# A change to a kernel

A Trainium2 kernel in raw Bass. Each change is traced through the code before it is run; then its result is given, and at the end why.

## The inputs

From the reference program:

~~~python
D_MODEL = 1024
BATCH = 1
SEQ = 512
DEPTH = 1
CHUNK = 64
Q_BLOCK = 128
HEAD_DIM = 64
N_HEADS_SPARSE = 8
N_HEADS_SB = 8
W_SPARSE = N_HEADS_SPARSE * HEAD_DIM
W_SB = N_HEADS_SB * HEAD_DIM
N_IDX_HEADS = 8
IDX_DIM = 64
INDEX_TOPK = 256
N_BUCKETS = 32
MAX_DISTANCE = 128
D_FF = -(-8 * D_MODEL // (3 * 256)) * 256
RMS_EPS = 1e-6
IN_SIZES = (W_SPARSE, W_SPARSE, W_SPARSE,
            N_IDX_HEADS * IDX_DIM, IDX_DIM, N_IDX_HEADS,
            W_SB, W_SB, W_SB,
            D_MODEL, D_MODEL)
IN_WIDTH = sum(IN_SIZES)
kernel_name = 'hybrid_dsa_stickbreaking_block'
_drawn_inputs = setup_inputs
def setup_inputs(seed: int = 0) -> dict:
    key = jax.random.key(seed)
    ks = jax.random.split(key, 16)
    f32 = jnp.float32
    def w(k, shape, fan_in):
        return jax.random.normal(k, shape, f32) * fan_in ** -0.5
    def gain(k):
        return 1.0 + 0.05 * jax.random.normal(k, (DEPTH, D_MODEL), f32)
    return {
        'x': jax.random.normal(ks[0], (BATCH, SEQ, D_MODEL), f32),
        'w_in': w(ks[1], (DEPTH, D_MODEL, IN_WIDTH), D_MODEL),
        'w_branch_sparse': w(ks[2], (DEPTH, W_SPARSE, D_MODEL), W_SPARSE),
        'w_branch_sb': w(ks[3], (DEPTH, W_SB, D_MODEL), W_SB),
        'w_out': w(ks[4], (DEPTH, D_MODEL, D_MODEL), D_MODEL),
        'w_gate_up': w(ks[5], (DEPTH, D_MODEL, 2 * D_FF), D_MODEL),
        'w_down': w(ks[6], (DEPTH, D_FF, D_MODEL), D_FF),
        'g_pre_mix': gain(ks[7]),
        'g_post_mix': gain(ks[8]),
        'g_pre_ffn': gain(ks[9]),
        'g_post_ffn': gain(ks[10]),
        'rel_bias': 0.5 * jax.random.normal(ks[11], (N_BUCKETS, N_HEADS_SPARSE), f32),
    }
def setup_inputs(seed=0):
    import zlib
    import numpy as np
    out = dict(_drawn_inputs(seed))
    spreads = {}
    factors = {}
    for name, (base, spread) in spreads.items():
        noise = np.random.default_rng([zlib.crc32(name.encode()), seed]).standard_normal(out[name].shape)
        drawn = base * np.exp(spread * noise) if base else spread * noise
        out[name] = __import__('jax').numpy.asarray(drawn.astype(out[name].dtype))
    for name, factor in factors.items():
        out[name] = (out[name] * factor).astype(out[name].dtype)
    return out
~~~

## The kernel

This version passes the check below. Parts that the changes do not touch are left out, as marked.

~~~python
import math
from contextlib import ExitStack
import numpy as np
import concourse.bass as bass
from concourse import mybir
F32 = mybir.dt.float32
F32R = mybir.dt.float32r
ACT = mybir.ActivationFunctionType
ALU = mybir.AluOpType
P = 128
D, S = 1024, 512
KC = D // P
TB = S // P
HD = 64
HEADS = 8
PAIRS = HEADS // 2
CHUNK = 64
TOPK = min(256, S // 4)
FF = -(-8 * D // (3 * 256)) * 256
# ... lines 20 to 25 stand in the diff
COL_QB = COL_KI + HD + HEADS
COL_KB, COL_VB = COL_QB + W, COL_QB + 2 * W
COL_GA = COL_QB + 3 * W
COL_GB = COL_GA + D
KW = HD + HEADS
# ... lines 31 to 36 left out
T_GA = T_QKA + 2 * PAIRS
T_GB = T_GA + KC
# ... lines 39 to 45 stand in the diff
ALL = 2 * HEADS
FILL = T_BR - T_FILL
GATES = T_GA - T_FILL
READ = PAIRS + 2
LAST = 4
# ... lines 51 to 57 left out
SHARE = 256
def fill_range(i, part):
    first = FIRST_FILL + i * sum(STEPS) + sum(STEPS[:part])
# ... lines 61 to 63 left out
def t5_bucket(rel):
    half = BUCKETS // 2
# ... lines 66 to 81 left out
def build(nc, first, gain_cols, first_kw, x, w_in, w_branch_sparse, w_branch_sb, w_out, w_gate_up, w_down,
          g_pre_mix, g_post_mix, g_pre_ffn, g_post_ffn, rel_bias, out):
    ctx = ExitStack()
    def sem(name):
        return ctx.enter_context(nc.semaphore(name))
    top = [0]
    def sb(name, cols, dt=F32, rows=P):
        shape = [rows] + (list(cols) if isinstance(cols, (list, tuple)) else [cols])
        t = nc.alloc_sbuf_tensor_at(name, shape, dt, offset=base + top[0])
        top[0] += -(-int(np.prod(shape[1:])) * 4 // 32) * 32
        return t
    base = -(-nc.sbuf_base // 512) * 512
    h_hi, h_lo = sb("h_hi", [KC, S], F32R), sb("h_lo", [KC, S], F32R)
    raw = sb("raw", [4, 1024])
    w_hi_at = top[0]
    w_hi, w_lo = sb("w_hi", [2, 1024], F32R), sb("w_lo", [2, 1024], F32R)
    ident = sb("ident", P)
    rel_in_rows = sb("rel_in_rows", HEADS, rows=BUCKETS)
    sumsq, var, std, rstd = (sb(n, 4 * TB + 1) for n in ("sumsq", "var", "std", "rstd"))
# ... lines 101 to 104 left out
    rel_far = sb("rel_far", 1, rows=HEADS)
    g_cols = sb("g_cols", KC)
    eps = sb("eps", 1)
    top[0] = zone1 = -(-top[0] // 512) * 512
# ... lines 109 to 113 left out
    zone2 = top[0]
# ... lines 115 to 123 left out
    end = top[0]
    top[0] = zone2
# ... lines 126 to 131 left out
    top[0] = zone2
    wi_t = sb("wi_t", S)
    r_row = sb("r_row", S)
    top[0] = ki_at
    x_square = sb("x_square", D)
    top[0] = w_hi_at
    warm, ones = sb("warm", P), sb("ones", P, F32R)
    r_hi, r_lo = sb("r_hi", TB, F32R), sb("r_lo", TB)
    top[0] = w_hi_at + 4 * D
    kw_raw = sb("kw_raw", [KC, KW])
    top[0] = w_hi_at + 4 * 2 * D
    wq_raw = sb("wq_raw", [RING, S])
    assert top[0] <= w_hi_at + 4 * 4 * D
    top[0] = zone2 - 4 * TRI
    kw_hi, kw_lo = sb("kw_hi", [KC, KW], F32R), sb("kw_lo", [KC, KW], F32R)
    assert top[0] <= zone2
    top[0] = zone1
# ... lines 149 to 152 left out
    top[0] = after_xg
    wv_hi, wv_lo = sb("wv_hi", [LAST, 1024], F32R), sb("wv_lo", [LAST, 1024], F32R)
    top[0] = heads_out
    wq_hi, wq_lo = sb("wq_hi", [KC, S], F32R), sb("wq_lo", [KC, S], F32R)
    top[0] = heads_out
    relu_buf = sb("relu_buf", [2, TRI])
    top[0] = heads_out
    keep_buf = sb("keep_buf", TRI)
    top[0] = heads_out + 4 * KC * S
    ends = sb("ends", TRI)
    top[0] = zone1
    wo_hi, wo_lo = sb("wo_hi", [LAST, D], F32R), sb("wo_lo", [LAST, D], F32R)
    wu_hi, wu_lo = sb("wu_hi", [2, D], F32R), sb("wu_lo", [2, D], F32R)
    top[0] = zone1
# ... lines 167 to 181 stand in the diff
    def bank(b, cols=512):
        return ps[:, b, 0:cols]
# ... lines 184 to 190 left out
    f_dram = nc.dram_tensor("f_dram", (HEADS, 384), F32, kind="Internal").ap()
    f_copies = nc.dram_tensor("f_copies", (HEADS, P, 384), F32, kind="Internal").ap()
# ... lines 193 to 204 stand in the diff
        "xg_hi_done", "xg_lo_done", "wq_hi_early_done", "wq_hi_done", "wq_lo_done")
    chunk_done, qi_rest_done = sems("chunk_done", "qi_rest_done")
    g_mix_in, g_ffn_in, g_out_in, wsb_in = sems("g_mix_in", "g_ffn_in", "g_out_in", "wsb_in")
    f_out, stored, toep_in = sem("f_out"), sem("stored"), sems("toep_in0", "toep_in1")
    raw_in, w_hi_done, w_lo_done, tile_done = sems("raw_in", "w_hi_done", "w_lo_done", "tile_done")
# ... lines 210 to 222 stand in the diff
    round_max, round_replaced, mask_done, far_masked = sems("round_max", "round_replaced", "mask_done", "far_masked")
    v_done, va_kept, vb_kept = sems("v_done", "va_kept", "vb_kept")
    qk_hi_done, q_lo_done, k_lo_done = sems("qk_hi_done", "q_lo_done", "k_lo_done")
    v_hi_done, v_lo_done, scores_done = sems("v_hi_done", "v_lo_done", "scores_done")
    out_done, o_hi_done, o_lo_done = sems("out_done", "o_hi_done", "o_lo_done")
    att_rest_done, att_out_done = sems("att_rest_done", "att_out_done")
    ends_done, keep_done, beta_done, scan_done = sems("ends_done", "keep_done", "beta_done", "scan_done")
    a_hi_done, a_lo_done = sems("a_hi_done", "a_lo_done")
    bias_mask_done, logits_done, neg_max_done, exp_done = sems("bias_mask_done", "logits_done", "neg_max_done", "exp_done")
    p_inv_done, probs_done, probs_turned = sems("p_inv_done", "probs_done", "probs_turned")
# ... lines 233 to 238 stand in the diff
    wup = w_gate_up[0].rearrange("(c p) n -> p c n", p=P)
    wbr = [w_branch_sparse[0].rearrange("(c p) n -> p c n", p=P),
           w_branch_sb[0].rearrange("(c p) n -> p c n", p=P)]
    block = ctx.enter_context(nc.Block())
    def at(i, n=1):
        return bass.ds(i, n)
    @block.sync
    def _(sp):
# ... lines 247 to 265 left out
        def pair(d, j, src, first=None):
            if not isinstance(d, int) or d >= 2:
                sp.wait_ge(w_lo_done, (d - 1) * 2)
            if not isinstance(d, int) or d >= 1:
                sp.wait_ge(raw_in, d * 32)
            if first:
                first(d, j)
            for u in range(2):
                dst, s = src(raw[:, at((d % 2) * 2 + u), :], j, u)
                sp.dma_start(dst, s).then_inc(raw_in, 16)
        def cols(w, first, step_j, step_u):
            def src(dst, j, u):
                return dst.rearrange("p o (c n) -> p (o c) n", c=KC), w[:, :, at(first + j * step_j + u * step_u, P)]
            return src
        def loop(first_tile, n, src):
            with sp.Fori(0, n) as j:
                pair(j + first_tile // 2, j, src)
        heads_b = cols(win, COL_QB, P, W)
        pair(T_QKB // 2, 0, heads_b)
        def v_rows(dst, j, u):
            d2 = dst.rearrange("p o (s n) -> p (o s) n", s=2)
            rows = w_in[0][at((2 * j + u) * P, P), :]
# ... lines 288 to 334 left out
        def rows(w):
            def src(dst, j, u):
                return dst.rearrange("p o n -> p (o n)"), w[at((2 * j + u) * P, P), :]
            return src
        for j in range(KC // 2):
            pair(T_OUT // 2 + j, j, rows(w_out[0]))
            if j < 2:
                sp.wait_ge(m_lo_done, 1)
                for t in (2 * j, 2 * j + 1):
                    sp.dma_start(x1[:, t, :], x_rows[:, t, :]).then_inc(x1_in[t], 16)
            if j == 2:
# ... lines 346 to 357 stand in the diff
        for n in range(2):
            sp.wait_ge(y_done[1], 2 + n)
            if n:
                sp.wait_ge(y_done[0], 3)
            half = slice(n * 512, (n + 1) * 512)
# ... lines 363 to 365 left out
    def _(pe):
        mm = nc.tensor.matmul
# ... lines 368 to 370 left out
        def chunk_mms(acc, slot, c, first, last, a_hi_, a_lo_, hi=w_hi, lo=w_lo):
# ... lines 372 to 376 left out
        def proj_part(acc, slot, c0, c1, hi=w_hi, lo=w_lo):
# ... lines 378 to 380 left out
        def proj_blocks(i, t0, t1):
            hi, lo = (w_hi, w_lo) if i < 2 else (wu_hi, wu_lo)
# ... lines 383 to 386 left out
        def token_block(t, slot, act_hi_, act_lo_, first, last, hi=w_hi, lo=w_lo):
# ... lines 388 to 392 left out
        def token_tile(slot, act_hi_, act_lo_, first, last, order=range(TB), before=None, signal=None,
                       hi=w_hi, lo=w_lo):
            for i, t in enumerate(order):
                if before:
                    before(i)
                ins = token_block(t, slot, act_hi_, act_lo_, first, last, hi, lo)
                if signal is not None and i < TB - 1:
                    ins.then_inc(signal, 1)
            return ins
# ... lines 402 to 408 left out
        def block_by_block(end, hi, lo, acts, ready, before=None, lead=LAST, blocks=TB):
# ... lines 410 to 427 left out
        def first_part(tile, u, t0, t1):
            if t0 == 0:
                weights(tile + u)
            pe.wait_ge(h_lo_done, t1)
# ... lines 432 to 438 stand in the diff
            for j in range(PAIRS):
                if first and j == PAIRS // 2:
                    pe.wait_ge(wq_hi_early_done, 1)
                ins = mm(bank(j), w[:, c, j * P:(j + 1) * P], act[:, c, :], start=first, stop=last)
# ... lines 443 to 449 stand in the diff
                mm(bank(7), ones[:, :], diag_lo, start=False, stop=True).then_inc(r_spread, 1)
# ... lines 451 to 468 left out
        for c in range(KC):
            acc = ps[0:KW, 6, :]
# ... lines 471 to 474 left out
        def indexer_scores(h):
# ... lines 476 to 487 left out
            for b in (3, 2, 1):
                n, rows = (b + 1) * P, slice(b * P, (b + 1) * P)
# ... lines 490 to 617 left out
        for c in range(KC // 2):
            pe.wait_ge(m_lo_done, c + 1)
            weights(T_OUT + c)
            token_tile(c % 2, m_hi[:, c, :], m_lo[:, c, :], c == 0, False,
                       order=(0, 2, 1, 3) if c == 0 else range(TB),
                       before=out_banks if c == 0 else None).then_inc(tile_done, 1)
# ... lines 624 to 634 left out
        def up(j):
            for u in range(2):
                for g in range(2):
                    weights(T_UP + 4 * j + 2 * u + g)
# ... lines 639 to 659 stand in the diff
                down(j * 2 + u, u, False)
        block_by_block(T_END, wd_hi, wd_lo, [(h_hi[:, i, :], h_lo[:, i, :]) for i in range(LAST)],
                       lambda i: activations(FC - LAST + i), lead=2, blocks=TB - 1)
        block_in_halves(TB - 1, wd_hi, wd_lo, [(h_hi[:, i, :], h_lo[:, i, :]) for i in range(LAST)])
# ... lines 664 to 674 stand in the diff
        def split_qk(i):
            g, h = i // 2, i % 2
            r = slice(HD * h, HD * h + HD)
# ... lines 678 to 692 left out
        def square(k, t, src, dst):
            run(dst, src, ACT.Square, accum_out=sumsq[:, k * TB + t:k * TB + t + 1]).then_inc(squared[k], 1)
# ... lines 695 to 723 left out
        sc.sem_inc(acc_free, PAIRS)
        sc.wait_ge(g_cols_in, 16)
        round_x(0)
# ... lines 727 to 733 stand in the diff
        for c in range(TB + 1, KC):
            round_x(c)
# ... lines 736 to 756 left out
        def split_value(c):
            hi, _, slot = value_slot(c)
# ... lines 759 to 842 left out
        def gate(slot):
# ... lines 844 to 881 left out
        split(T_OUT // 2 + 1, 1)
        for c in range(KC // 2, KC):
            sc.wait_ge(raw_in, (T_OUT + c) // 2 * 32 + 32)
            sc.wait_ge(m_lo_done, KC)
# ... lines 886 to 897 stand in the diff
        nc.scalar.preload_act_table(ACT.Sqrt)
        def square_out(t):
            square_sum(1, t, T_OUT + KC, 0)
# ... lines 901 to 921 left out
        second_norm(2)
        second_norm(3)
# ... lines 924 to 938 stand in the diff
            run(w_hi[:, u, :], raw[:, (T_UP + u) % 4, :], ACT.Copy).then_inc(w_hi_done, 1)
            if u == 0:
# ... lines 941 to 954 stand in the diff
            c = FC - LAST + i
            sc.wait_ge(raw_in, (T_DOWN + c) // 2 * 32 + 32)
            run(wd_hi[:, i, :], raw[:, (T_DOWN + c) % 4, :], ACT.Copy).then_inc(w_hi_done, 1)
# ... lines 958 to 964 stand in the diff
                sc.wait_ge(block_done, 2 * (TB - 1) + 1)
            else:
                sc.wait_ge(tile_done, T_END - LAST + 1)
            k = 4 * TB - 1 + n
            run(silu[:, n, :], bank(2 * TB - 2 + n), ACT.Square, accum_out=sumsq[:, k:k + 1]).then_inc(squared[3], 1)
        k = 4 * TB - 1
        sc.wait_ge(half_var, 1)
        sc.wait_ge(squared[3], TB + 1)
# ... lines 973 to 979 stand in the diff
        sub = ALU.subtract
        nc.gpsimd.memset(ones[:, :].bitcast(F32), 1.0).then_inc(const, 1)
        nc.gpsimd.memset(ident[:, :], 0.0).then_inc(const_gp, 1)
# ... lines 983 to 991 stand in the diff
            gp.wait_ge(w_lo_done, tiles)
            gp.wait_ge(q_lo_done, i + 2)
            gp.wait_ge(qk_hi_done, 3 * i + 1)
            nc.gpsimd.tensor_tensor(q_lo[r, h, :], proj[r, 2 * g, :], q_twice[r, h, :], sub).then_inc(q_lo_done, 1)
# ... lines 996 to 1031 left out
        def bias_part(first_run, end_run):
            for b, first, last in runs[first_run:end_run]:
                ins = nc.gpsimd.tensor_scalar(f_bias[:, first:last], rel_t[:, b:b + 1].to_broadcast([HEADS, last - first]),
                                              1.0, None, ALU.mult)
            return ins
# ... lines 1037 to 1043 stand in the diff
        gp.wait_ge(wq_lo_done, KC)
        nc.gpsimd.tensor_tensor(kw_lo[:, :, :], kw_raw[:, :, :], kw_hi[:, :, :], sub).then_inc(kw_lo_done, 1)
# ... lines 1046 to 1054 left out
        def split_value(c):
            hi, lo, slot = value_slot(c)
# ... lines 1057 to 1085 left out
        def split_fill(k):
            hi, lo, slot = fill_slot(k)
# ... lines 1088 to 1098 left out
        for i in range(ALL):
            first, end = fill_range(i, 0)
# ... lines 1101 to 1125 left out
        split(T_UP // 2, 0)
        split(T_UP // 2, 1)
        for u in range(2):
            gp.wait_ge(w_hi_done, T_UP + u + 3)
# ... lines 1130 to 1138 stand in the diff
            gp.wait_ge(w_hi_done, t + 1)
# ... lines 1140 to 1149 stand in the diff
        sub = ALU.subtract
        def inverse(k, t):
            i = slice(k * TB + t, k * TB + t + 1)
# ... lines 1153 to 1155 left out
        def scale_rows(k, t, dst, src, gain):
            inverse(k, t)
            stt(dst, src, rstd[:, k * TB + t:k * TB + t + 1], gain, ALU.mult, ALU.mult).then_inc(x_normed, 1)
        def rest_turned(t):
            ve.wait_ge(h_hi_done, t + 1)
# ... lines 1161 to 1168 stand in the diff
            stt(xg_lo[:, c, :], x_t[:, c, :], g_cols[:, c:c + 1], xg_hi[:, c, :], ALU.mult, sub).then_inc(xg_lo_done, 1)
        def make_h(c):
            if c >= 2:
                ve.wait_ge(xh_lo_done, c - 1)
            stt(bank(4 + c % 2), x_t[:, c, :], g_cols[:, c:c + 1], bank(7), ALU.mult, ALU.mult).then_inc(xh_made, 1)
        def rest_h(c):
            ve.wait_ge(xh_hi_done, c + 1)
            tt(h_lo[:, c, :], bank(4 + c % 2), h_hi[:, c, :], sub).then_inc(xh_lo_done, 1)
# ... lines 1177 to 1184 stand in the diff
            tt(qi_lo[:, t, :], bank(t), qi_hi[:, t, :], sub).then_inc(qi_rest_done, 1)
        def round_wq(c):
            ve.wait_ge(wq_in[c], 16)
            half = 0 if c else W // 2
# ... lines 1189 to 1198 left out
        rest_x(TB)
        ve.wait_ge(ident_turned, 1)
# ... lines 1201 to 1213 stand in the diff
        ve.wait_ge(r_spread, 1)
# ... lines 1215 to 1383 left out
        def two_banks(t):
            return ps[:, 2 * t:2 * t + 2, :].rearrange("p b n -> p (b n)")
        def scale_sum(dst, norm, t, gain):
            inverse(norm, t)
            stt(dst, two_banks(t), rstd[:, norm * TB + t:norm * TB + t + 1], gain[:, :],
                ALU.mult, ALU.mult).then_inc(y_normed, 1)
# ... lines 1390 to 1417 left out
        def up(j):
            for u in range(2):
                ve.wait_ge(silu_done, j * 2 + (u + 1))
                ve.wait_ge(tile_done, j * 4 + (T_UP + 2 * u + 2))
                tt(act[:, at(j * 2 + u), :], silu[:, at(u), :], ps[:, 2 * u + 1:2 * u + 2, :], ALU.mult).then_inc(act_done, 1)
        def rest_act(j):
# ... lines 1424 to 1433 stand in the diff
            c = FC - LAST + i
            ve.wait_ge(d_hi_done, c + 1)
# ... lines 1436 to 1445 stand in the diff
        tt(bank(2 * t), bank(2 * t), g_out_row[:, halves[0]], ALU.mult).then_inc(y_normed, 1)
        ts(var[:, i:i + 1], sumsq[:, i:i + 1], 1.0 / D, EPS, ALU.mult, ALU.add).then_inc(half_var, 1)
        ve.wait_ge(squared[3], TB + 1)
        tt(bank(2 * t + 1), bank(2 * t + 1), g_out_row[:, halves[1]], ALU.mult).then_inc(y_normed, 1)
        inverse(3, t)
        ve.wait_ge(y_normed, 2 * TB + 1)
        for n, cols in enumerate((512, 512 - SHARE)):
            if n:
                ve.wait_ge(share_scaled, 1)
            part = slice(n * 512, n * 512 + cols)
# ... lines 1456 to 1459 left out
def kernel(**inputs):
# ... lines 1461 to 1468 left out
    for name, a in laid.items():
        arrays[f"in_{name}"] = np.ascontiguousarray(a)
        args.append(nc.dram_tensor(f"in_{name}", a.shape, F32, kind="ExternalInput").ap())
    for name in _INS:
        a = np.ascontiguousarray(inputs[name])
        arrays[f"in_{name}"] = a
        args.append(nc.dram_tensor(f"in_{name}", a.shape, mybir.dt.from_np(a.dtype), kind="ExternalInput").ap())
    args.append(nc.dram_tensor("out", (1, S, D), F32, kind="ExternalOutput").ap())
    build(nc, *args)
    return run_bass_kernel_spmd(nc, [arrays], core_ids=[0]).results[0]["out"]
~~~

## The check

Each version is built for the chip and then run in the instruction-level simulator with its race detector on. The run must end, and the outputs must be finite and agree with the reference within bounds. A version can fail by a data race, a semaphore race, a deadlock, NaN or inf, wrong values, a read of memory that it has not written, or a refusal by the build. The simulator fills memory that was never written with NaN and refuses most reads of bytes that still belong to an earlier tile. The race detector takes semaphore waits and drains, with what follows from them, as order. Queue order serves between TensorE's matmuls and transposes, except in the row-tile case below; on another engine it does not order a compute instruction's write after an earlier compute instruction's read, whatever the distance. It also counts as data races, when nothing orders them, two engines on one PSUM bank and 32-partition quadrant, reads included; two matmuls from different row tiles of one tiling mode into one bank and quadrant; and two Pool instructions in which different Q7 cores both read or both write the same 16 partitions, the cores being counted from each operand's start partition. A wait on an engine's compute instruction covers its earlier compute instructions. Most reads of SBUF or PSUM bytes last written under another tensor's name are refused, padding included.

## Change 1, to the kernel above

~~~diff
--- before.py
+++ after.py
@@ -20,6 +20,9 @@
 FC = FF // P
 EPS = 1e-6
 BUCKETS, MAX_DISTANCE = 32, 128
+HALF = S // 2
+Q = KC // 2 * P
+SEVENS = FC - 4
 W = HEADS * HD
 COL_QA, COL_KA, COL_VA, COL_QI = 0, W, 2 * W, 3 * W
 COL_KI = 4 * W
@@ -39,7 +42,8 @@
 T_BR = T_GB + KC
 T_OUT = T_BR + KC
 T_UP = T_OUT + KC
-T_DOWN = T_UP + 2 * FC
+PLAIN = 4
+T_DOWN = T_UP + 2 * PLAIN
 T_END = T_DOWN + FC
 PACK = {4: 0, 3: 512, 1: 896, 2: 1024}
 TRI = 1280
@@ -167,15 +171,49 @@
     wd_hi, wd_lo = sb("wd_hi", [LAST, D], F32R), sb("wd_lo", [LAST, D], F32R)
     top[0] = zone1
     act = sb("act", [FC, S])
-    d_hi, d_lo = sb("d_hi", [2, S], F32R), sb("d_lo", [2, S], F32R)
-    silu = sb("silu", [2, S])
+    sets_at = top[0]
+    top[0] = sets_at + 4 * 3 * D
     y_buf = sb("y_buf", [TB, D])
-    g_mix_row, g_out_row, g_ffn_row = sb("g_mix_row", D), sb("g_out_row", D), sb("g_ffn_row", D)
+    rows_at = top[0]
+    g_mix_row = sb("g_mix_row", D)
+    top[0] += 4 * D
+    g_ffn_row = sb("g_ffn_row", D)
+    gate_2 = sb("gate_2", HALF)
     assert top[0] <= zone2
     top[0] = zone2
     m_hi, m_lo = sb("m_hi", [KC, S], F32R), sb("m_lo", [KC, S], F32R)
     x1 = sb("x1", [TB, D])
-    top[0] = end = max(end, top[0])
+    silu = sb("silu", [2, S])
+    p1_kept, p5_kept, u2, u3 = (sb(n, HALF) for n in ("p1_kept", "p5_kept", "u2", "u3"))
+    top[0] = sets_at
+    quart_hi, quart_lo = [sb("quart_hi0", 3 * Q, F32R)], [sb("quart_lo0", 3 * Q, F32R)]
+    sum_hi, sum_lo = [sb("sum_hi0", 4 * Q, F32R)], [sb("sum_lo0", 4 * Q, F32R)]
+    assert top[0] <= rows_at
+    top[0] = rows_at
+    quart_hi.append(sb("quart_hi1", 3 * Q, F32R))
+    quart_lo.append(sb("quart_lo1", 3 * Q, F32R))
+    assert top[0] <= zone2 - 4 * HALF
+    top[0] = w_hi_at
+    sum_hi.append(sb("sum_hi1", 4 * Q, F32R))
+    sum_lo.append(sb("sum_lo1", 4 * Q, F32R))
+    sums = []
+    for n in range(2):
+        top[0] = w_hi_at + 4 * 4 * Q if n else rows_at - 4 * 4 * Q
+        sums.append(sb(f"sums{n}", 4 * Q))
+    top[0] = sets_at
+    wn_hi, wn_lo = sb("wn_hi", [2, D], F32R), sb("wn_lo", [2, D], F32R)
+    d_hi, d_lo = sb("d_hi", [2, S], F32R), sb("d_lo", [2, S], F32R)
+    g_out_row = sb("g_out_row", D)
+    assert top[0] <= rows_at
+    top[0] = zone2
+    t_hi, t_lo = sb("t_hi", [4, KC // 2, HALF], F32R), sb("t_lo", [4, KC // 2, HALF], F32R)
+    top[0] = zone2 + 4 * KC * S
+    t_sums = sb("t_sums", [4, KC // 2, HALF])
+    top[0] = zone2
+    y_end = sb("y_end", [TB, D])
+    top[0] = zone1 + 4 * 8 * S
+    early, late = sb("early", [KC, HALF]), sb("late", [KC // 2, HALF])
+    top[0] = end
     f_bias = sb("f_bias", 384, rows=HEADS)
     ps = ctx.enter_context(nc.psum_tensor("ps", [P, 8, 512], F32))
     flat = ps[:, :, :].rearrange("p b n -> p (b n)")
@@ -193,12 +231,12 @@
     def sems(*names):
         return [sem(n) for n in names]
     diag_hi, diag_lo = h_lo[:, KC - 2, :], h_lo[:, KC - 1, :]
-    r_hi_done, r_lo_done = sem("r_hi_done"), sem("r_lo_done")
+    r_done = sem("r_done")
     x_in_got, x1_in = sems(*(f"x_in_got{t}" for t in range(TB))), sems(*(f"x1_in{t}" for t in range(TB)))
     small_in, kw_in, g_cols_in = sems("small_in", "kw_in", "g_cols_in")
     x_t_in, wq_in = sems(*(f"x_t_in{c}" for c in range(KC))), sems(*(f"wq_in{c}" for c in range(KC)))
     qi_twice_in = sems(*(f"qi_twice_in{t}" for t in range(PAIRS)))
-    warm_done, ident_turned, diag_done, r_spread, r_kept = sems("warm_done", "ident_turned", "diag_done", "r_spread", "r_kept")
+    ident_turned, diag_done, r_spread, r_kept = sems("ident_turned", "diag_done", "r_spread", "r_kept")
     wq_part_done = sem("wq_part_done")
     xh_made, xh_hi_done, xh_lo_done, ki_scaled = sems("xh_made", "xh_hi_done", "xh_lo_done", "ki_scaled")
     xg_hi_done, xg_lo_done, wq_hi_early_done, wq_hi_done, wq_lo_done = sems(
@@ -210,13 +248,13 @@
     acc_free = sem("acc_free")
     squared, root_done, inverse_done = (
         sems(*(f"{n}{k}" for k in range(4))) for n in ("squared", "root_done", "inverse_done"))
-    eps_set = sem("eps_set")
+    warm_eps_set = sem("warm_eps_set")
     x_normed, block_turned, h_hi_done, h_lo_done = sems("x_normed", "block_turned", "h_hi_done", "h_lo_done")
     block_done, y_normed, x1_done = sems("block_done", "y_normed", "x1_done")
     share_scaled = sem("share_scaled")
     y_done, half_var = sems("y_done0", "y_done1"), sem("half_var")
     const, const_gp, edges_done = sems("const", "const_gp", "edges_done")
-    small_turned, far_kept, small_kept = sems("small_turned", "far_kept", "small_kept")
+    small_turned, small_kept = sems("small_turned", "small_kept")
     kw_hi_done, kw_lo_done, kw_done, wi_done, w_tok_done = sems("kw_hi_done", "kw_lo_done", "kw_done", "wi_done", "w_tok_done")
     wi_t_done, ki_hi_done, ki_halves_done, qi_hi_done, ki_zeroed = sems("wi_t_done", "ki_hi_done", "ki_halves_done", "qi_hi_done", "ki_zeroed")
     idx_scores, idx_relu, idx_summed = sems("idx_scores", "idx_relu", "idx_summed")
@@ -233,6 +271,10 @@
     sigmoid_done, gated, mixed, summed = sems("sigmoid_done", "gated", "mixed", "summed")
     m_hi_done, m_lo_done = sems("m_hi_done", "m_lo_done")
     silu_done, act_done, d_hi_done, d_lo_done = sems("silu_done", "act_done", "d_hi_done", "d_lo_done")
+    early_made, t_hi_done, t_done = sems("early_made", "t_hi_done", "t_done")
+    up_in, sum_made, parts_hi_done, parts_lo_done, last_lo_done = sems(
+        "up_in", "sum_made", "parts_hi_done", "parts_lo_done", "last_lo_done")
+    product_done, product_kept, summed_up = sems("product_done", "product_kept", "summed_up")
     out_rows = out[0].rearrange("(t p) d -> p t d", p=P)
     x_rows = x[0].rearrange("(t p) d -> p t d", p=P)
     win = w_in[0].rearrange("(c p) n -> p c n", p=P)
@@ -346,12 +388,38 @@
                 sp.wait_ge(m_lo_done, KC)
                 sp.dma_start(g_mix_row[:, :], g_post_mix[0:1, :].partition_broadcast(P)).then_inc(g_mix_in, 16)
                 sp.dma_start(g_ffn_row[:, :], g_pre_ffn[0:1, :].partition_broadcast(P)).then_inc(g_ffn_in, 16)
-        for j in range(2):
+        for j in range(PLAIN):
             pair(T_UP // 2 + j, j, cols(wup, 0, P, FF))
-        sp.dma_start(g_out_row[:, :], g_post_ffn[0:1, :].partition_broadcast(P)).then_inc(g_out_in, 16)
-        with sp.Fori(2, FC) as j:
-            pair(j + T_UP // 2, j, cols(wup, 0, P, FF))
-        loop(T_DOWN, FC // 2, rows(w_down[0]))
+        def quarters(p, v):
+            gate, up_ = (raw[:, 2 * v + u, :].rearrange("p (c n) -> p c n", c=KC) for u in range(2))
+            sp.dma_start(gate, wup[:, :, at(p * P + PLAIN * P, P)]).then_inc(up_in, 16)
+            for k in range(2):
+                half = slice(KC // 2 * (1 - k), KC // 2 * (2 - k))
+                sp.dma_start(up_[:, KC // 2 * k:KC // 2 * k + KC // 2, :],
+                             wup[:, half, at(p * P + (PLAIN * P + FF), P)]).then_inc(up_in, 16)
+        def raw_free(n):
+            sp.wait_ge(sum_made, n * 4)
+            sp.wait_ge(parts_lo_done, n * 3)
+            sp.wait_ge(last_lo_done, n)
+        sp.wait_ge(raw_in, T_DOWN * 16)
+        for p in range(2):
+            sp.wait_ge(w_lo_done, T_DOWN - 2 + 2 * p)
+            if p:
+                sp.wait_ge(up_in, 48)
+            quarters(p, p)
+        for p in range(2, SEVENS):
+            sp.wait_ge(up_in, p * 48)
+            raw_free(p - 1)
+            quarters(p, p % 2)
+        sp.wait_ge(up_in, 48 * SEVENS)
+        for k in range(2):
+            raw_free(SEVENS - 1 + k)
+            pair(T_DOWN // 2 + k, k, rows(w_down[0]))
+            if k == 0:
+                sp.wait_ge(product_done, 7 * (SEVENS - 1))
+                sp.dma_start(g_out_row[:, :], g_post_ffn[0:1, :].partition_broadcast(P)).then_inc(g_out_in, 16)
+        with sp.Fori(2, FC // 2) as j:
+            pair(j + T_DOWN // 2, j, rows(w_down[0]))
         for t in range(TB - 1):
             sp.wait_ge(y_done[t // 2], t % 2 + 1)
             sp.dma_start(out_rows[:, t, :], x1[:, t, :]).then_inc(stored, 16)
@@ -432,7 +500,7 @@
             ins = proj_blocks(u, t0, t1)
             if t1 == TB:
                 ins.then_inc(tile_done, 1)
-        pe.wait_ge(warm_done, 1)
+        pe.wait_ge(warm_eps_set, 1)
         for _ in range(WARM):
             mm(bank(4)[:, 0:P], warm[:, :], warm[:, :], start=True, stop=True)
         def first_pass(w, act, c, first, last):
@@ -443,7 +511,7 @@
             return ins
         for c in range(KC):
             if c == TB + 1:
-                pe.wait_ge(small_kept, 1)
+                pe.wait_ge(small_kept, 2)
                 pe.wait_ge(diag_done, 1)
                 mm(bank(7), ones[:, :], diag_hi, start=True, stop=False)
                 pe.wait_ge(diag_done, 2)
@@ -639,21 +707,66 @@
                     if g == 0:
                         pe.wait_ge(act_done, 2 * j + u + 1)
                     proj_part(bank(2 * u + g), g, 0, KC).then_inc(tile_done, 1)
-        with pe.Fori(1, FC // 2) as j:
-            up(j)
+        up(1)
+        def product(acc, hi, lo, first_col, b_hi, b_lo, first):
+            for c in range(KC // 2):
+                col = slice(first_col + c * P, first_col + (c + 1) * P)
+                mm(acc, hi[:, col], b_hi[:, c, :], start=first and c == 0, stop=False, skip_group_check=True)
+                mm(acc, hi[:, col], b_lo[:, c, :], start=False, stop=False, skip_group_check=True)
+                ins = mm(acc, lo[:, col], b_hi[:, c, :], start=False, stop=c == KC // 2 - 1, skip_group_check=True)
+            return ins
+        def h_quarter(k, t):
+            part = slice(KC // 2 * k, KC // 2 * (k + 1)), slice(HALF * t, HALF * (t + 1))
+            return h_hi[:, part[0], part[1]], h_lo[:, part[0], part[1]]
+        def t_sum(i):
+            return t_hi[:, i, :, :], t_lo[:, i, :, :]
+        def seven(p, v):
+            first_bank = 4 - 4 * v
+            a, b1, c, b2 = (bank(first_bank + n, HALF) for n in range(4))
+            q_hi_, q_lo_, s_hi_, s_lo_ = quart_hi[v], quart_lo[v], sum_hi[v], sum_lo[v]
+            pe.wait_ge(parts_hi_done, p * 3 + 1)
+            pe.wait_ge(parts_lo_done, p * 3 + 1)
+            pe.wait_ge(silu_done, p * 2 + 1)
+            product(a, q_hi_, q_lo_, 0, *h_quarter(0, 0), True).then_inc(product_done, 1)
+            pe.wait_ge(parts_hi_done, p * 3 + 2)
+            pe.wait_ge(parts_lo_done, p * 3 + 2)
+            pe.wait_ge(summed_up, p * 5 + 1)
+            product(b1, s_hi_, s_lo_, Q, *t_sum(2), True).then_inc(product_done, 1)
+            pe.wait_ge(summed_up, p * 5 + 4)
+            product(c, s_hi_, s_lo_, 0, *t_sum(0), True).then_inc(product_done, 1)
+            pe.wait_ge(parts_hi_done, p * 3 + 3)
+            pe.wait_ge(parts_lo_done, p * 3 + 3)
+            pe.wait_ge(summed_up, p * 5 + 5)
+            product(b2, s_hi_, s_lo_, 2 * Q, *t_sum(1), True).then_inc(product_done, 1)
+            pe.wait_ge(product_kept, p * 2 + 1)
+            product(a, q_hi_, q_lo_, Q, *h_quarter(1, 0), False).then_inc(product_done, 1)
+            pe.wait_ge(product_kept, p * 2 + 2)
+            product(c, s_hi_, s_lo_, 3 * Q, *h_quarter(1, 1), False).then_inc(product_done, 1)
+            pe.wait_ge(last_lo_done, p + 1)
+            pe.wait_ge(summed_up, p * 5 + 12)
+            product(b2, q_hi_, q_lo_, 2 * Q, *t_sum(3), False).then_inc(product_done, 1)
+        pe.wait_ge(t_hi_done, 5)
+        pe.wait_ge(t_done, 8)
+        seven(0, 0)
+        pe.wait_ge(act_done, 2 + PLAIN)
+        with pe.Fori(0, SEVENS // 2 - 1) as j:
+            for v in (1, 0):
+                seven(j * 2 + (2 - v), v)
+        seven(SEVENS - 1, 1)
         def activations(c):
             pe.wait_ge(d_hi_done, c + 1)
             pe.wait_ge(d_lo_done, c + 1)
         def down(c, u, first, order=range(TB), before=None):
             weights(c + T_DOWN)
             activations(c)
-            token_tile(u, d_hi[:, u, :], d_lo[:, u, :], first, False, order=order, before=before).then_inc(tile_done, 1)
+            token_tile(u, d_hi[:, u, :], d_lo[:, u, :], first, False, order=order, before=before,
+                       hi=wn_hi, lo=wn_lo).then_inc(tile_done, 1)
         def down_banks(i):
             if i == 0:
                 pe.wait_ge(act_done, 1 + FC)
-            if i == TB - 1:
+            if i == TB // 2:
                 pe.wait_ge(act_done, 2 + FC)
-        down(0, 0, True, order=(0, 2, 3, 1), before=down_banks)
+        down(0, 0, True, order=(2, 3, 0, 1), before=down_banks)
         down(1, 1, False)
         with pe.Fori(1, (FC - LAST) // 2) as j:
             for u in range(2):
@@ -664,11 +777,11 @@
     @block.scalar
     def _(sc):
         run = nc.scalar.activation
-        def split(d, u):
+        def split(d, u, hi=w_hi):
             sc.wait_ge(raw_in, d * 32 + 32)
             if not isinstance(d, int) or d >= 1:
                 sc.wait_ge(tile_done, d * 2 + (u - 1))
-            run(w_hi[:, at(u), :], raw[:, at((d % 2) * 2 + u), :], ACT.Copy).then_inc(w_hi_done, 1)
+            run(hi[:, at(u), :], raw[:, at((d % 2) * 2 + u), :], ACT.Copy).then_inc(w_hi_done, 1)
         def read_out(t, u, slot, scale):
             sc.wait_ge(tile_done, t + 1)
             run(proj[:, at(slot), :], ps[:, at(u), :], ACT.Copy, scale=scale).then_inc(acc_free, 1)
@@ -727,7 +840,7 @@
         for c in range(1, TB + 1):
             round_x(c)
             square_x(c - 1)
-        sc.wait_ge(eps_set, 1)
+        sc.wait_ge(warm_eps_set, 2)
         sc.wait_ge(ident_turned, 1)
         sc.wait_ge(squared[0], TB)
         run(bank(5)[:, P:P + TB], sumsq[:, 0:TB], ACT.Sqrt, scale=1.0 / D, bias=eps[:, 0:1]).then_inc(root_done[0], 1)
@@ -886,12 +999,12 @@
             run(wo_hi[:, c - KC // 2, :], raw[:, (T_OUT + c) % 4, :], ACT.Copy).then_inc(w_hi_done, 1)
         def two_banks(t):
             return ps[:, 2 * t:2 * t + 2, :].rearrange("p b n -> p (b n)")
-        def square_sum(k, t, end_tile, blocks):
+        def square_sum(k, t, end_tile, blocks, left=y_buf):
             if t < TB - 1:
                 sc.wait_ge(block_done, blocks + t + 1)
             else:
                 sc.wait_ge(tile_done, end_tile)
-            square(k, t, two_banks(t), y_buf[:, t, :])
+            square(k, t, two_banks(t), left[:, t, :])
         def square_x1(t):
             sc.wait_ge(x1_done, t + 1)
             square(2, t, x1[:, t, :], y_buf[:, t, :])
@@ -924,15 +1037,10 @@
         round_turned(2)
         nc.scalar.preload_act_table(ACT.Silu)
         round_turned(3)
-        def round_act(c, u):
-            sc.wait_ge(act_done, c + 3)
-            run(d_hi[:, at(u), :], act[:, at(c), :], ACT.Copy).then_inc(d_hi_done, 1)
-        def up(j):
-            for u in range(2):
-                split(j * 2 + (T_UP // 2 + u + 1), 0)
-                sc.wait_ge(act_done, j * 2 + (u + 1))
-                run(silu[:, u, :], bank(2 * u), ACT.Silu).then_inc(silu_done, 1)
-                split(j * 2 + (T_UP // 2 + u + 1), 1)
+        def halves_of(k):
+            return ps[:, 4 + k:7 + k:2, :].rearrange("p t (c n) -> p c t n", n=P)
+        sc.wait_ge(h_lo_done, TB)
+        run(late[:, :, :].rearrange("p c (t n) -> p c t n", n=P), halves_of(0), ACT.Copy).then_inc(t_hi_done, 1)
         sc.wait_ge(raw_in, T_UP // 2 * 32 + 96)
         for u in range(2):
             sc.wait_ge(tile_done, T_UP + u + 1)
@@ -941,14 +1049,68 @@
                 run(silu[:, 0, :], bank(0), ACT.Silu).then_inc(silu_done, 1)
         sc.wait_ge(tile_done, T_UP + 3)
         run(silu[:, 1, :], bank(2), ACT.Silu).then_inc(silu_done, 1)
-        with sc.Fori(1, FC // 2 - 1) as j:
-            up(j)
+        for n in range(2):
+            sc.wait_ge(t_done, 2 * n + 2)
+            for i in (2 * n, 2 * n + 1):
+                run(t_hi[:, i, :, :], t_sums[:, i, :, :], ACT.Copy).then_inc(t_hi_done, 1)
+        def quarters_hi(p, v):
+            sc.wait_ge(up_in, p * 48 + 48)
+            run(quart_hi[v][:, 0:2 * Q], raw[:, 2 * v, :], ACT.Copy)
+            run(quart_hi[v][:, 2 * Q:3 * Q], raw[:, 2 * v + 1, 0:Q], ACT.Copy).then_inc(parts_hi_done, 1)
+        def sums_hi(p, v, n):
+            sc.wait_ge(sum_made, p * 4 + (2 * n + 2))
+            part = slice(2 * Q * n, 2 * Q * (n + 1))
+            run(sum_hi[v][:, part], sums[v][:, part], ACT.Copy).then_inc(parts_hi_done, 1)
+        split(T_UP // 2 + 3, 0)
+        sc.wait_ge(act_done, 3)
+        run(silu[:, 0, :], bank(0), ACT.Silu).then_inc(silu_done, 1)
+        split(T_UP // 2 + 3, 1)
+        quarters_hi(0, 0)
+        sums_hi(0, 0, 0)
+        sums_hi(0, 0, 1)
+        sc.wait_ge(tile_done, T_DOWN - 1)
+        sc.wait_ge(act_done, 4)
+        run(silu[:, 1, :], bank(2), ACT.Silu).then_inc(silu_done, 1)
+        def first_kept(p, v):
+            sc.wait_ge(product_done, p * 7 + 1)
+            run(p1_kept[:, :], bank(4 - 4 * v, HALF), ACT.Copy).then_inc(product_kept, 1)
+        def fifth_kept(p, v):
+            sc.wait_ge(product_done, p * 7 + 3)
+            run(p5_kept[:, :], bank(4 - 4 * v + 2, HALF), ACT.Copy).then_inc(product_kept, 1)
+        def silu_gates(p, v):
+            sc.wait_ge(product_done, p * 7 + 5)
+            sc.wait_ge(act_done, p + (2 + PLAIN))
+            run(silu[:, 0, 0:HALF], bank(4 - 4 * v, HALF), ACT.Silu).then_inc(silu_done, 1)
+            sc.wait_ge(summed_up, p * 5 + 14)
+            run(silu[:, 0, HALF:S], gate_2[:, :], ACT.Silu).then_inc(silu_done, 1)
+        def window(p, v):
+            quarters_hi(p + 1, 1 - v)
+            first_kept(p, v)
+            fifth_kept(p, v)
+            sums_hi(p + 1, 1 - v, 0)
+            sums_hi(p + 1, 1 - v, 1)
+            silu_gates(p, v)
+        sc.wait_ge(tile_done, T_DOWN)
+        window(0, 0)
+        with sc.Fori(0, SEVENS // 2 - 1) as j:
+            for v in (1, 0):
+                sc.wait_ge(product_done, j * 14 + 7 * (2 - v))
+                window(j * 2 + (2 - v), v)
+        def round_act(c, u):
+            sc.wait_ge(act_done, c + 3)
+            run(d_hi[:, at(u), :], act[:, at(c), :], ACT.Copy).then_inc(d_hi_done, 1)
+        p = SEVENS - 1
+        sc.wait_ge(product_done, 7 * p)
+        split(T_DOWN // 2, 0, wn_hi)
+        first_kept(p, 1)
+        split(T_DOWN // 2, 1, wn_hi)
+        fifth_kept(p, 1)
         round_act(0, 0)
         round_act(1, 1)
-        up(FC // 2 - 1)
+        silu_gates(p, 1)
         with sc.Fori(0, (FC - LAST) // 2 - 1) as j:
             for u in range(2):
-                split(j + (T_DOWN // 2 + 1), u)
+                split(j + (T_DOWN // 2 + 1), u, wn_hi)
                 round_act(j * 2 + (u + 2), u)
         sc.wait_ge(d_lo_done, 2 * LAST)
         for i in range(LAST):
@@ -958,7 +1120,7 @@
             run(h_hi[:, i, :], act[:, c, :], ACT.Copy).then_inc(d_hi_done, 1)
         nc.scalar.preload_act_table(ACT.Sqrt)
         for t in range(TB - 1):
-            square_sum(3, t, T_END, TB - 1)
+            square_sum(3, t, T_END, TB - 1, y_end)
             root(3, t)
         for n in range(2):
             if n == 0:
@@ -973,7 +1135,7 @@
         run(std[:, k:k + 1], sumsq[:, k + 1:k + 2], ACT.Sqrt, scale=1.0 / D, bias=var[:, k:k + 1]).then_inc(root_done[3], 1)
         sc.wait_ge(inverse_done[3], TB)
         sc.wait_ge(y_normed, 2 * TB + 1)
-        run(y_buf[:, TB - 1, D - SHARE:D], bank(2 * TB - 1)[:, 512 - SHARE:512], ACT.Copy,
+        run(y_end[:, TB - 1, D - SHARE:D], bank(2 * TB - 1)[:, 512 - SHARE:512], ACT.Copy,
             scale=rstd[:, k:k + 1]).then_inc(share_scaled, 1)
     @block.gpsimd
     def _(gp):
@@ -983,9 +1145,9 @@
         gp.wait_ge(const_gp, 1)
         nc.gpsimd.affine_select(ident[:, :], ident[:, :], pattern=[[-1, P]], base=0, channel_multiplier=1,
                                 compare_op=ALU.not_equal, fill=1.0).then_inc(const, 1)
-        def split(d, u):
+        def split(d, u, hi=w_hi, lo=w_lo):
             gp.wait_ge(w_hi_done, d * 2 + (u + 1))
-            nc.gpsimd.tensor_tensor(w_lo[:, at(u), :], raw[:, at((d % 2) * 2 + u), :], w_hi[:, at(u), :], sub).then_inc(w_lo_done, 1)
+            nc.gpsimd.tensor_tensor(lo[:, at(u), :], raw[:, at((d % 2) * 2 + u), :], hi[:, at(u), :], sub).then_inc(w_lo_done, 1)
         def split_qk(i, tiles):
             g, h = i // 2, i % 2
             r = slice(HD * h, HD * h + HD)
@@ -1037,7 +1199,7 @@
         for c in range(KC):
             rest_wq(c)
             if c == 2:
-                gp.wait_ge(small_kept, 1)
+                gp.wait_ge(small_kept, 2)
             if 2 <= c < KC - 1:
                 bias_part(4 * (c - 2), 4 * (c - 1))
         gp.wait_ge(kw_hi_done, 1)
@@ -1130,9 +1292,25 @@
             if u == 0:
                 gp.wait_ge(x_normed, 2)
             nc.gpsimd.tensor_tensor(wu_lo[:, u, :], raw[:, (T_UP + 2 + u) % 4, :], wu_hi[:, u, :], sub).then_inc(w_lo_done, 1)
-        with gp.Fori(T_UP // 2 + 2, (T_END - LAST) // 2) as d:
+        gp.wait_ge(x_normed, TB)
+        for k in range(2):
+            part = slice(KC // 2 * k, KC // 2 * (k + 1))
+            nc.gpsimd.tensor_tensor(early[:, part, :], h_hi[:, part, 0:HALF], h_lo[:, part, 0:HALF],
+                                    ALU.add).then_inc(early_made, 1)
+        for d in range(T_UP // 2 + 2, T_DOWN // 2):
             for u in range(2):
                 split(d, u)
+        def last_quarter(p, v):
+            gp.wait_ge(parts_hi_done, p * 3 + 1)
+            part = slice(2 * Q, 3 * Q)
+            nc.gpsimd.tensor_tensor(quart_lo[v][:, part], raw[:, 2 * v + 1, 0:Q], quart_hi[v][:, part],
+                                    sub).then_inc(last_lo_done, 1)
+        with gp.Fori(0, SEVENS // 2) as j:
+            for v in range(2):
+                last_quarter(j * 2 + v, v)
+        with gp.Fori(T_DOWN // 2, (T_END - LAST) // 2) as d:
+            for u in range(2):
+                split(d, u, wn_hi, wn_lo)
         gp.wait_ge(d_lo_done, 4 * LAST)
         for i in range(LAST):
             t = T_END - LAST + i
@@ -1140,10 +1318,10 @@
             nc.gpsimd.tensor_tensor(wd_lo[:, i, :], raw[:, t % 4, :], wd_hi[:, i, :], sub).then_inc(w_lo_done, 1)
         for t in range(2):
             gp.wait_ge(y_normed, TB + t + 1)
-            nc.gpsimd.tensor_tensor(x1[:, t, :], x1[:, t, :], y_buf[:, t, :], ALU.add).then_inc(y_done[0], 1)
+            nc.gpsimd.tensor_tensor(x1[:, t, :], x1[:, t, :], y_end[:, t, :], ALU.add).then_inc(y_done[0], 1)
         gp.wait_ge(share_scaled, 1)
         t, share = TB - 1, slice(D - SHARE, D)
-        nc.gpsimd.tensor_tensor(x1[:, t, share], x1[:, t, share], y_buf[:, t, share], ALU.add).then_inc(y_done[0], 1)
+        nc.gpsimd.tensor_tensor(x1[:, t, share], x1[:, t, share], y_end[:, t, share], ALU.add).then_inc(y_done[0], 1)
     @block.vector
     def _(ve):
         stt, tt, ts = nc.vector.scalar_tensor_tensor, nc.vector.tensor_tensor, nc.vector.tensor_scalar
@@ -1161,8 +1339,8 @@
             b = 2 * t
             tt(h_lo[:, :, t * P:(t + 1) * P], flat[:, b * 512:(b + 2) * 512].rearrange("p (c n) -> p c n", n=P),
                h_hi[:, :, t * P:(t + 1) * P], sub).then_inc(h_lo_done, 1)
-        nc.vector.memset(warm[:, :], 0.0).then_inc(warm_done, 1)
-        nc.vector.memset(eps[:, :], EPS).then_inc(eps_set, 1)
+        nc.vector.memset(warm[:, :], 0.0).then_inc(warm_eps_set, 1)
+        nc.vector.memset(eps[:, :], EPS).then_inc(warm_eps_set, 1)
         ve.sem_inc(act_done, 2)
         def rest_x(c):
             ve.wait_ge(xg_hi_done, c + 1)
@@ -1177,8 +1355,8 @@
         def rel_kept():
             far = t5_bucket(-MAX_DISTANCE - 1)
             ve.wait_ge(small_turned, 1)
-            nc.vector.tensor_copy(rel_far[:, :], ps[0:HEADS, 7, far:far + 1]).then_inc(far_kept, 1)
-            ve.wait_ge(far_kept, 1)
+            nc.vector.tensor_copy(rel_far[:, :], ps[0:HEADS, 7, far:far + 1]).then_inc(small_kept, 1)
+            ve.wait_ge(small_kept, 1)
             ts(rel_t[:, :], ps[0:HEADS, 7, 0:BUCKETS], rel_far[:, 0:1], None, sub).then_inc(small_kept, 1)
         def rest_qi(t):
             ve.wait_ge(qi_hi_done, t + 1)
@@ -1201,13 +1379,13 @@
         ve.wait_ge(root_done[0], 1)
         nc.vector.reciprocal(rstd[:, 0:TB], bank(5)[:, P:P + TB]).then_inc(inverse_done[0], 1)
         ve.wait_ge(inverse_done[0], 1)
-        nc.vector.tensor_copy(r_hi[:, :], rstd[:, 0:TB]).then_inc(r_hi_done, 1)
-        ve.wait_ge(r_hi_done, 1)
+        nc.vector.tensor_copy(r_hi[:, :], rstd[:, 0:TB]).then_inc(r_done, 1)
+        ve.wait_ge(r_done, 1)
         turned = bank(5, P).unsqueeze(1).to_broadcast([P, TB, P])
         tt(diag_hi.rearrange("p (t n) -> p t n", n=P), turned,
            r_hi[:, :].unsqueeze(2).to_broadcast([P, TB, P]), ALU.mult).then_inc(diag_done, 1)
-        tt(r_lo[:, :], rstd[:, 0:TB], r_hi[:, :], sub).then_inc(r_lo_done, 1)
-        ve.wait_ge(r_lo_done, 1)
+        tt(r_lo[:, :], rstd[:, 0:TB], r_hi[:, :], sub).then_inc(r_done, 1)
+        ve.wait_ge(r_done, 2)
         tt(diag_lo.rearrange("p (t n) -> p t n", n=P), turned,
            r_lo[:, :].unsqueeze(2).to_broadcast([P, TB, P]), ALU.mult).then_inc(diag_done, 1)
         rest_x(TB + 1)
@@ -1424,10 +1602,113 @@
             for u in range(2):
                 ve.wait_ge(d_hi_done, j * 2 + (u + 1))
                 tt(d_lo[:, at(u), :], act[:, at(j * 2 + u), :], d_hi[:, at(u), :], sub).then_inc(d_lo_done, 1)
-        with ve.Fori(0, FC // 2 - 1) as j:
-            up(j)
+        ve.wait_ge(early_made, 2)
+        ve.wait_ge(t_hi_done, 1)
+        def t_plain(i):
+            return t_sums[:, i, :, :]
+        def in_blocks(part):
+            return part.rearrange("p c (t n) -> p c t n", n=P)
+        late_down = ps[:, 5:8:2, :].rearrange("p t (c n) -> p c t n", n=P)
+        tt(t_plain(0), early[:, 0:KC // 2, :], late[:, :, :], sub).then_inc(t_done, 1)
+        tt(in_blocks(t_plain(1)), late_down, in_blocks(late[:, :, :]), sub).then_inc(t_done, 1)
+        ve.wait_ge(t_done, 1)
+        for t in range(2):
+            col = slice(t * P, (t + 1) * P)
+            ins = stt(t_plain(2)[:, :, col], t_plain(0)[:, :, col], -1.0, late_down[:, :, t, :], ALU.mult, sub)
+        ins.then_inc(t_done, 1)
+        ve.wait_ge(t_done, 3)
+        stt(t_plain(3), t_plain(2), -1.0, early[:, KC // 2:KC, :], ALU.mult, sub).then_inc(t_done, 1)
+        up(0)
+        def t_rest(i):
+            ve.wait_ge(t_hi_done, i + 2)
+            ve.wait_ge(t_done, 4)
+            tt(t_lo[:, i, :, :], t_plain(i), t_hi[:, i, :, :], sub).then_inc(t_done, 1)
+        for i in range(4):
+            t_rest(i)
+        def quarter(v, n):
+            return raw[:, 2 * v + n // 2, n % 2 * Q:(n % 2 + 1) * Q]
+        def sum_of(p, v, i, x_, y_, made=None):
+            if made:
+                ve.wait_ge(sum_made, p * 4 + made)
+            tt(sums[v][:, i * Q:(i + 1) * Q], x_, y_, ALU.add).then_inc(sum_made, 1)
+        def sum_part(v, i):
+            return sums[v][:, i * Q:(i + 1) * Q]
+        def first_sums(p, v):
+            ve.wait_ge(up_in, p * 48 + 48)
+            sum_of(p, v, 0, quarter(v, 3), quarter(v, 2))
+            sum_of(p, v, 2, quarter(v, 0), quarter(v, 3))
+        def second_sum(p, v):
+            sum_of(p, v, 1, sum_part(v, 0), quarter(v, 0), 1)
+        def third_sum(p, v):
+            sum_of(p, v, 3, sum_part(v, 1), quarter(v, 1), 3)
+        def quarters_rest(p, v):
+            ve.wait_ge(parts_hi_done, p * 3 + 1)
+            tt(quart_lo[v][:, 0:2 * Q], raw[:, 2 * v, :], quart_hi[v][:, 0:2 * Q], sub).then_inc(parts_lo_done, 1)
+        def sums_rest(p, v, n):
+            ve.wait_ge(sum_made, p * 4 + 4)
+            ve.wait_ge(parts_hi_done, p * 3 + (n + 2))
+            part = slice(2 * Q * n, 2 * Q * (n + 1))
+            tt(sum_lo[v][:, part], sums[v][:, part], sum_hi[v][:, part], sub).then_inc(parts_lo_done, 1)
+        def products(v):
+            return (bank(4 - 4 * v + n, HALF) for n in range(4))
+        def sum_u2(p, v):
+            ve.wait_ge(product_kept, p * 2 + 1)
+            ve.wait_ge(product_done, p * 7 + 2)
+            ve.wait_ge(summed_up, p * 5 + 10)
+            tt(u2[:, :], bank(4 - 4 * v + 1, HALF), p1_kept[:, :], ALU.add).then_inc(summed_up, 1)
+        def sum_u3(p, v):
+            ve.wait_ge(product_done, p * 7 + 4)
+            ve.wait_ge(summed_up, p * 5 + 11)
+            tt(u3[:, :], bank(4 - 4 * v + 3, HALF), u2[:, :], ALU.add).then_inc(summed_up, 1)
+        def up_2(p):
+            ve.wait_ge(product_kept, p * 2 + 2)
+            ve.wait_ge(summed_up, p * 5 + 12)
+            ve.wait_ge(act_done, p + (2 + PLAIN))
+            tt(silu[:, 1, HALF:S], u3[:, :], p5_kept[:, :], ALU.add).then_inc(summed_up, 1)
+        def gate_two(p, v):
+            ve.wait_ge(product_done, p * 7 + 6)
+            ve.wait_ge(silu_done, p * 2 + PLAIN)
+            tt(gate_2[:, :], bank(4 - 4 * v + 2, HALF), u2[:, :], ALU.add).then_inc(summed_up, 1)
+        def finish_pair(p, v):
+            ve.wait_ge(product_done, p * 7 + 7)
+            tt(silu[:, 1, 0:HALF], bank(4 - 4 * v + 3, HALF), u2[:, :], ALU.add).then_inc(summed_up, 1)
+            ve.wait_ge(silu_done, p * 2 + (PLAIN + 2))
+            ve.wait_ge(summed_up, p * 5 + 15)
+            stt(act[:, at(p + PLAIN), :], silu[:, 1, :], -1.0, silu[:, 0, :], ALU.mult, ALU.mult).then_inc(act_done, 1)
+        first_sums(0, 0)
+        second_sum(0, 0)
+        third_sum(0, 0)
+        quarters_rest(0, 0)
+        sums_rest(0, 0, 0)
+        sums_rest(0, 0, 1)
+        up(1)
+        ve.sem_inc(summed_up, 10)
+        def window(p, v):
+            n, w = p + 1, 1 - v
+            first_sums(n, w)
+            sum_u2(p, v)
+            second_sum(n, w)
+            quarters_rest(n, w)
+            sum_u3(p, v)
+            up_2(p)
+            third_sum(n, w)
+            sums_rest(n, w, 0)
+            gate_two(p, v)
+            sums_rest(n, w, 1)
+        ve.wait_ge(tile_done, T_DOWN)
+        window(0, 0)
+        with ve.Fori(0, SEVENS // 2 - 1) as j:
+            for v in (1, 0):
+                finish_pair(j * 2 + (1 - v), 1 - v)
+                window(j * 2 + (2 - v), v)
+        p = SEVENS - 1
+        finish_pair(p - 1, 0)
+        sum_u2(p, 1)
+        sum_u3(p, 1)
+        up_2(p)
         rest_act(0)
-        up(FC // 2 - 1)
+        gate_two(p, 1)
+        finish_pair(p, 1)
         with ve.Fori(1, (FC - LAST) // 2) as j:
             rest_act(j)
         for i in range(LAST):
@@ -1436,10 +1717,10 @@
             tt(h_lo[:, i, :], act[:, c, :], h_hi[:, i, :], sub).then_inc(d_lo_done, 1)
         ve.wait_ge(g_out_in, 16)
         for t in range(TB - 1):
-            scale_sum(y_buf[:, t, :], 3, t, g_out_row)
+            scale_sum(y_end[:, t, :], 3, t, g_out_row)
         ve.wait_ge(x1_done, TB)
         ve.wait_ge(y_normed, TB + TB - 1)
-        tt(x1[:, TB - 2, :], x1[:, TB - 2, :], y_buf[:, TB - 2, :], ALU.add).then_inc(y_done[1], 1)
+        tt(x1[:, TB - 2, :], x1[:, TB - 2, :], y_end[:, TB - 2, :], ALU.add).then_inc(y_done[1], 1)
         t, i = TB - 1, 4 * TB - 1
         halves = [slice(n * 512, (n + 1) * 512) for n in range(2)]
         ve.wait_ge(squared[3], TB)
~~~

### Trace

1. The diff, hunk by hunk.
 - Constants: HALF = 256, Q = 512, SEVENS = 18 (FC = 22), PLAIN = 4. `T_DOWN = T_UP + 8`.
 - SBUF: `d_*`, `silu` and the gain rows move. New tensors are `quart_*`, `sum_*`, `sums`, `wn_*`, `t_*`, `y_end`, `early`, `late`, `gate_2`, `p1_kept`, `p5_kept`, `u2`, `u3`.
 - Semaphores: `r_done`, `warm_eps_set` and a shared `small_kept` are merged. New ones are `up_in`, `sum_made`, `parts_*`, `last_lo_done`, `product_*`, `summed_up`, `early_made`, `t_*`.
 - SP: quarter loads into `raw`.
 - PE: `seven` on banks 4-7 (v = 0) or 0-3 (v = 1).
 - ACT, Pool, DVE: the splits, sums and combinations that feed `seven` and use its products. The tail uses `y_end`.

2. Merged semaphores. `warm_eps_set`: the two memsets are on DVE; PE waits 1 for `warm`, the first, and ACT waits 2 for `eps`. `r_done`: 1 after `r_hi`, 2 after `r_lo`, in DVE order. `small_kept`: 1 is `rel_far`, 2 is `rel_t`, and the outside waits became 2. All closed by the single incrementing engine.

3. Is the algebra right? With A = [[G0, G1], [-U0, -U1]], `quarters` puts up chunks 4-7 first, so quarters 0..3 are G0, G1, U1, U0. Sum0 = U0+U1 = -S1, sum1 = sum0+G0 = -S2, sum2 = G0+U0 = S3, sum3 = sum1+G1 = S4. Banks 4 and 6 give B12, banks 5 and 7 give B22. So t0 = B11-B12 = -T1, t1 = T3, t2 = -T2, t3 = T4. The seven products are then P1, P6, P5, P7, then P2 added in a, P3 in c, and U1·T4 (= -P4) in b2. The up half comes out negated and `stt(act..., -1.0, ...)` restores it. The values close.

4. PSUM reuse. `ve.sem_inc(summed_up, 10)` stands for two earlier blocks. Bank b1 at p waits 5p+1, which is `sum_u2(p-2)` = 10+5(p-2)+1. Bank c waits 5p+4, `gate_two(p-2)`. Bank b2 waits 5p+5, `finish_pair(p-2)`. Bank a waits `silu_done` 2p+1 = 4+2(p-2)+1. For p = 1, `act_done` ≥ 6 says that the four plain blocks have left banks 0-3. For p = 17 the same formulas hold; the loop covers 1..16. Each continuing product starts with `start=False`, and as the Trainium skill says of PSUM, a matmul without the first flag adds where the bit is set; each product's first matmul set these columns' bits and no other group starts in that bank. Closed.

5. Kept operands. Can `fifth_kept(p+1)` overwrite `p5_kept` while `up_2(p)` reads it? ACT ran `silu_gates(p)` before, waiting `summed_up` 5p+14, and `up_2` is 5p+13. `p1_kept` is safe because PE's seventh product of p waits 5p+12, after `sum_u2`. `gate_2` is rewritten after `silu_done` 2p+4, all gates of p-1. Closed.

6. Raw slots. For p ≥ 2, `raw_free(p-1)` asks `sum_made` 4(p-1), `parts_lo_done` 3(p-1) and `last_lo_done` p-1, so blocks up to p-2 are finished with their slot. For p = 0 and 1 the waits on `w_lo_done` are T_DOWN-2 and T_DOWN. The parity of T_DOWN/2 depends on lines left out.

7. Overlays. `rows_at` is `sets_at` plus 7168 columns; `sum_lo0` occupies its last 2048, and `sums0` is at `rows_at - 4 * 4 * Q`, the same bytes. Likewise `sums1` equals `sum_lo1`, over the old `w_lo`. Does `first_sums(p+2)` destroy `sum_lo` under PE's seven(p)? It runs in `window(p+1)`, after `finish_pair(p)` waited `product_done` 7p+7. Closed. `quart_hi` is rewritten after `product_done` 7p in ACT's loop: 14j+7(2-v) is 7p. `sum_hi1` over `w_hi` follows `tile_done` T_DOWN. `quart_hi0` covers part of `wu_lo`, but `split(T_UP // 2 + 3, 0)` has already waited for tile T_UP+5. Closed.

8. The `sum_made` handoff. DVE's order per block is `first_sums`: sum0 (count 4p+1), sum2 (4p+2); then `second_sum`: sum1 (4p+3); then `third_sum`: sum3 (4p+4). DVE's own lines agree: `sum_part(v, 0), quarter(v, 0), 1` waits for sum0, and `sum_part(v, 1), quarter(v, 1), 3` waits for sum1 at 3. ACT's `sums_hi` has `sc.wait_ge(sum_made, p * 4 + (2 * n + 2))` and `part = slice(2 * Q * n, 2 * Q * (n + 1))`. For n = 0 it waits 4p+2 and reads columns 0..1023, sum0 and sum1. At 4p+2 only sum0 and sum2 are complete. For n = 1 it waits 4p+4, which suffices.

9. Does another edge order sum1 before that read? Trip p = 0: ACT's `quarters_hi(0, 0)` waits only `up_in` 48, SP's loads. Then `sums_hi(0, 0, 0)` waits `sum_made` 2. The preceding ACT waits, `act_done` 3 and `tile_done`, follow from plain block 0, before `first_sums`. No DVE completion after sum2 stands before the read, so DVE's write of `sums0[:, 512:1024]` and ACT's read are unordered.

10. Middle trip p = 1, inside `window(0, 0)`: ACT waits `product_done` 3 in `fifth_kept`; PE's third product waits `summed_up` 4, met by the initial 10, so it says nothing of `second_sum(1, 1)`. Then `sum_made` ≥ 6, while sum1 of block 1 is 7. At p = 17 it is `sum_made` ≥ 70 against 71. The same gap exists on every trip.

11. Could the read fail differently? ACT may start as soon as sum2 completes, while DVE is still on sum1; reading early would meet older bytes of that region, under `y_buf`'s name at p = 0. Whether it is early depends on timing: ACT first copies 1024 and 512 columns in `quarters_hi`, while DVE does three 512-column adds. The missing order is there on all schedules; the stale read on some.

12. Remaining places. Pool's `last_quarter` waits 3p+1 of `parts_hi_done`. In the DVE tail, `rest_act(0)` needs `d_hi_done` from `round_act(0)` and `(1)`, whose ACT waits `act_done` 3 and 4 are long met; ACT reaches them after `fifth_kept(17)`, which needs nothing later from DVE. No cycle is seen. `y_end` over `t_hi` follows all products.

13. Weighing. The deciding fault is ACT's `sums_hi` for n = 0, which asks for count 4p+2 where sum1 is the third increment. It is met already at block 0 and is unordered on every schedule, so the race detector should report a data race on `sums`. A refusal of the stale bytes is the second possibility, and wrong values the third.

Verdict before the run: it fails with a data race (chance of passing: 4 in 100).

### Result

The version failed with a data race.

~~~text
RaceCondition: Single-core race (core 0)
READ(sums0_142) without proper synchronization with prior op WRITE(sums0_142) which is DVE instruction #445, but this READ is only synchronized with DVE instructions through #444.
Prior Instruction I-6348 : DVE TensorTensor wait:S[sum_made]>=1 out=[dt.float32@sums0_142_set+512:[[2048, 128], [1, 512]]] in=[dt.float32@sums0_142_set:[[2048, 128], [1, 512]], dt.float32@raw_51_set:[[4096, 128], [1, 512]]] op=AluOpType.add  update:S[sum_made]++1
Current Instruction I-4794 : ACT Activation wait:S[sum_made]>=2 out=[dt.float32r@sum_hi0_136_set:[[2048, 128], [1, 1024]]] in=[dt.float32@sums0_142_set:[[2048, 128], [1, 1024]], 0, 1, 0] func=ActivationFunctionType.Copy  update:S[parts_hi_done]++1
~~~

## Trying a fix

Step 8's fault: I-4794 is `sums_hi(0, 0, 0)` waiting `sum_made` 2, which covers DVE through #444; I-6348, DVE #445, writes sum1 at `sums0` column 512. The n = 0 wait must ask for 4p+3; n = 1 keeps 4p+4.

~~~diff
--- before.py
+++ after.py
@@ -1059,5 +1059,5 @@
             run(quart_hi[v][:, 2 * Q:3 * Q], raw[:, 2 * v + 1, 0:Q], ACT.Copy).then_inc(parts_hi_done, 1)
         def sums_hi(p, v, n):
-            sc.wait_ge(sum_made, p * 4 + (2 * n + 2))
+            sc.wait_ge(sum_made, p * 4 + (n + 3))
             part = slice(2 * Q * n, 2 * Q * (n + 1))
             run(sum_hi[v][:, part], sums[v][:, part], ACT.Copy).then_inc(parts_hi_done, 1)
~~~

The waits become 4p+3 and 4p+4, so sum1 and then sum3 precede ACT's reads on every trip. No cycle follows: `second_sum` of the next block needs `first_kept` and the second product, both reached without that next block's `sums_hi`, and `third_sum` needs nothing later. The in-place `sum_lo` writes still wait for `parts_hi_done`. A fault in an overlay or raw slot whose earlier users are left out could still show. Chance of passing: 86 in 100.

The patched version passed the check.

The pass confirms that the changed wait closes the race and that no second fault shows in the simulator; the patched version was not run on a chip. It cures the fault and gives up no legal overlap, since the copy reads sum1. The forecast's "`third_sum` needs nothing later" is false: it follows `sum_u3` and `up_2`, which wait for `product_done` 7p+4 and `product_kept` 2p+2. Both come without the next block's `sums_hi`, so no cycle arises.

## Why change 1 failed

The rule, from the message and the code: a wait on a count that compute instructions raise orders the producer's compute instructions up to that increment and none after it. The kernel before the change had no `sums` to hand over, so nothing there needed this order. On a chip, the Trainium skill's architecture page calls unsynced concurrent access to the same memory a real hazard; an early copy would round old bytes into `sum_hi`.

The trace in hindsight. Steps 8 and 9 decided it, and the message confirms their counts.

Step 1 is false where it says that the gain rows move: by the printed offsets `g_mix_row` stays at `sets_at` plus 7168 columns and `g_ffn_row` at plus 9216, and only `g_out_row` moves, from plus 8192 to plus 6144. The verdict does not rest on it.

Step 9 is inexact where it draws ACT's `tile_done` waits from plain block 0: the counts `T_UP`+5 and `T_UP`+6 are the two tiles of plain block 2, which PE starts after `act_done` 3. Their printed waits name no later DVE count, so the conclusion stands.

Step 6 left the parity of `T_DOWN`/2 to unprinted lines. The patched version, which differs from the failing one only in the `sums_hi` wait, passed, so that doubt brought no fault in the simulator. Step 11's stale read was not reported.

To carry over. When one semaphore counts several results that another engine reads by range, list the producer's increments in issue order and check that the awaited count, or another wait, covers every result in the range, especially where the production order differs from the storage order.
